# A change to a kernel

A Trainium2 kernel in Tile for eight cores. Each change is traced through the code before it is run; then its result is given, and at the end why.

## The inputs

From the reference program:

~~~python
D_MODEL = 1024
BATCH = 1
SEQ = 1024
DEPTH = 1
D_MIX = D_MODEL
GDN_HEADS = 4
GDN_HEAD_DIM = 128
GDN_WIDTH = GDN_HEADS * GDN_HEAD_DIM
POOL_WINDOWS = (2, 4, 8, 16)
POOL_GROUPS = len(POOL_WINDOWS)
POOL_WIDTH = D_MIX - GDN_WIDTH
POOL_GROUP_DIM = POOL_WIDTH // POOL_GROUPS
CONV_K = 4
CHUNK = 64
D_FF = ((8 * D_MODEL // 3 + 255) // 256) * 256
D_IN = 4 * GDN_WIDTH + 2 * GDN_HEADS + POOL_WIDTH
N_MOD = 9
EPS = 1e-6
kernel_name = "hybrid_gdn_pool_macaron_adaln"
_drawn_inputs = setup_float32
def setup_float32(seed: int = 0) -> dict:
    key = jax.random.key(0)
    ks = jax.random.split(key, 24)
    f32 = jnp.float32
    L, D = DEPTH, D_MODEL
    def nrm(k, shape, scale):
        return jax.random.normal(k, shape, f32) * scale
    def gain(k, shape):
        return 1.0 + 0.02 * jax.random.normal(k, shape, f32)
    dt = jnp.exp(jax.random.uniform(ks[11], (L, GDN_HEADS), f32, np.log(1e-3), np.log(1e-1)))
    return {
        "x": nrm(ks[0], (BATCH, SEQ, D), 1.0),
        "c": nrm(ks[1], (BATCH, D), 1.0),
        "w_ada": nrm(ks[2], (L, D, N_MOD * D), 0.5 * D ** -0.5),
        "b_ada": nrm(ks[3], (L, N_MOD * D), 0.01),
        "norm_ffn1": gain(ks[4], (L, D)),
        "ffn1_gate": nrm(ks[5], (L, D, D_FF), D ** -0.5),
        "ffn1_up": nrm(ks[6], (L, D, D_FF), D ** -0.5),
        "ffn1_down": nrm(ks[7], (L, D_FF, D), D_FF ** -0.5),
        "norm_mix": gain(ks[8], (L, D)),
        "w_in": nrm(ks[9], (L, D, D_IN), D ** -0.5),
        "conv_w": nrm(ks[10], (L, CONV_K, 3 * GDN_WIDTH), CONV_K ** -0.5),
        "a_log": jnp.log(jax.random.uniform(ks[12], (L, GDN_HEADS), f32, 1.0, 16.0)),
        "dt_bias": dt + jnp.log(-jnp.expm1(-dt)),
        "gdn_norm": gain(ks[13], (L, GDN_HEAD_DIM)),
        "pool_w": nrm(ks[14], (L, POOL_GROUPS, POOL_GROUP_DIM, POOL_GROUP_DIM), POOL_GROUP_DIM ** -0.5),
        "pool_scale": gain(ks[15], (L, POOL_WIDTH)),
        "w_out": nrm(ks[16], (L, D_MIX, D), D_MIX ** -0.5),
        "norm_ffn2": gain(ks[17], (L, D)),
        "ffn2_gate": nrm(ks[18], (L, D, D_FF), D ** -0.5),
        "ffn2_up": nrm(ks[19], (L, D, D_FF), D ** -0.5),
        "ffn2_down": nrm(ks[20], (L, D_FF, D), D_FF ** -0.5),
        "final_norm": gain(ks[21], (D,)),
    }
def setup_float32(seed=0):
    import zlib
    import numpy as np
    out = dict(_drawn_inputs(seed))
    spreads = {}
    factors = {'b_ada': 5.518,
     'norm_ffn1': 8.0,
     'norm_mix': 8.0,
     'a_log': 2.745,
     'gdn_norm': 38.744,
     'pool_scale': 28.714,
     'norm_ffn2': 40.699,
     'final_norm': 7.84}
    for name, (base, spread) in spreads.items():
        noise = np.random.default_rng([zlib.crc32(name.encode()), seed]).standard_normal(out[name].shape)
        drawn = base * np.exp(spread * noise) if base else spread * noise
        out[name] = __import__('jax').numpy.asarray(drawn.astype(out[name].dtype))
    for name, factor in factors.items():
        out[name] = (out[name] * factor).astype(out[name].dtype)
    return out
def setup_inputs():
    return {k: jnp.asarray(v).astype(jnp.bfloat16) for k, v in setup_float32(0).items()}
~~~

## The kernel

This version passes the check below. Parts that the changes do not touch are left out, as marked.

~~~python
import itertools
import math
import concourse.bass as bass
from concourse import mybir
from concourse.libnrt import PhysicalAddress, get_dma_mask_from_physical, logical_to_physical_core_id
BF = mybir.dt.bfloat16
F32 = mybir.dt.float32
I32 = mybir.dt.int32
AF = mybir.ActivationFunctionType
ALU = mybir.AluOpType
AX = mybir.AxisListType
GROUPS = [list(range(8))]
ALL = ("core_a", "core_b", "hbm")
EPS = 1e-6
HL = 16
TE = 128 + HL
OW = 1026
SENDS = ((0, 640), (640, 896), (896, OW))
COLS = [0, 320, 640, 896, 1024]
DIAGS = [t * 12 + b + h for b in (4, 8, 0) for h in range(4) for t in range(4)]
PRE = 132
KSTEPS = [[(3 * r + c, r) for r in range(7)] + ([(21, 7)] if c == 2 else []) for c in range(3)]
def input_shard_spec():
    return {"w_ada": (None, ALL, None), "c": (None, ALL)}
def kernel(tc, ins, outs):
    nc = tc.nc
    pid = nc.partition_id()
# ... lines 28 to 38 left out
def _body(tc, nc, pid, ins, outs, cp, bp, aw, ap, wp, op, pp, pq):
    def bank(name, dtype=F32):
        return pp.tile([128, 512 if dtype == F32 else 1024], dtype, tag="bank", name=name)
    def bank2(name, dtype=F32):
        return pq.tile([128, 512 if dtype == F32 else 1024], dtype, tag="bank2", name=name)
    def H(t, h):
        return t[:, h * 128:(h + 1) * 128]
    def pv(t, n):
        return t.rearrange("p (h t) -> p h t", h=n)
    def W(name, shape, dtype, offset):
        return aw.tile(shape, dtype, name=name, offset=offset)
    def P(name, shape, dtype, offset):
        return ap.tile(shape, dtype, name=name, offset=offset)
    def exchange(out, in_, **kw):
        with tc.collective(replica_groups=GROUPS, shared_outs=[out], sems=1) as cc:
            (recv,) = cc.sems
            inc = cc.remote_dma_broadcast_einops(out, in_, remote_sem=recv, **kw)
            cc.wait_inc(recv, inc, acquire=[out])
    def dep(later, earlier, sync=True):
        tc.add_manual_dep(later.ins, earlier.ins.name, mybir.DependencyInfo(
            mybir.DependencyClass.Sync if sync else mybir.DependencyClass.NoSync, mybir.DependencyReason.DATA), reason="order")
    tab = {"load": None, "users": []}
    def table(name):
        ld = nc.scalar.preload_act_table_set(name)
        for ins_ in tab["users"]:
            dep(ld, ins_, False)
        tab["load"], tab["users"] = ld, []
    def act_t(*a, **kw):
        ins_ = nc.scalar.activation(*a, **kw)
        dep(ins_, tab["load"], False)
        tab["users"].append(ins_)
        return ins_
    loads = []
    def load(out, in_, lag=3):
        ins_ = nc.sync.dma_start(out=out, in_=in_)
        if lag and len(loads) >= lag:
            dep(ins_, loads[-lag])
        loads.append(ins_)
        return ins_
    table("natural_log_exp_and_others")
    c_sb = cp.tile([128, 1], BF, name="c_sb")
    nc.sync.dma_start(out=c_sb[:], in_=ins["c"][:].rearrange("o p -> p o"))
    xt = bp.tile([128, 8 * OW], BF, name="xt", tag="xt")[:, 0:8192].rearrange("p (i d) -> p i d", d=1024)
# ... lines 82 to 87 left out
    rowa = cp.tile([128, 128], BF, name="rowa")
    nc.sync.dma_start(out=rowa[0:72, :], in_=ins["b_ada"][0].rearrange("(a p) -> a p", p=128))
    nc.sync.dma_start(out=rowa[72:80, :], in_=ins["norm_ffn1"][0].rearrange("(a p) -> a p", p=128))
    rowb = cp.tile([32, 128], BF, name="rowb")
# ... lines 92 to 96 left out
    crow = cp.tile([48, 128], BF, name="crow")
# ... lines 98 to 102 left out
    g1 = bp.tile([128, 8, 384], BF, name="g1", tag="gw")
    u1 = bp.tile([128, 8, 384], BF, name="u1", tag="uw")
# ... lines 105 to 113 left out
    alog = cp.tile([128, 4], BF, name="alog")
    nc.sync.dma_start(out=alog[:], in_=ins["a_log"][0].partition_broadcast(128))
    dtb = cp.tile([128, 4], BF, name="dtb")
# ... lines 117 to 119 left out
    wd1 = bp.tile([128, 22, 1024], BF, name="wd1", tag="wd")
# ... lines 121 to 123 left out
    pw = bp.tile([128, 4, 128], BF, name="pw")
    load(pw[:], ins["pool_w"][0].rearrange("g i o -> i g o"))
    fnb = bp.tile([128, 1024], BF, name="fnb")
    load(fnb[:], ins["final_norm"][:].partition_broadcast(128))
    wsrc = cp.tile([128, 256], BF, name="wsrc")
    nc.gpsimd.memset(wsrc[:], 0.0)
    identf = cp.tile([128, 128], F32, name="identf")
# ... lines 131 to 133 left out
    ident = cp.tile([128, 128], BF, name="ident")
# ... lines 135 to 137 left out
    epst = cp.tile([128, 1], F32, name="epst")
    nc.vector.memset(epst[:], EPS)
    qbias = cp.tile([128, 1], F32, name="qbias")
    nc.vector.memset(qbias[:], -0.5 * math.log(128.0))
    onec = cp.tile([128, 1], F32, name="onec")
    nc.vector.memset(onec[:], 1.0)
    ones = cp.tile([128, 128], BF, name="ones")
    nc.vector.memset(ones[:], 1.0)
    ce = cp.tile([128, 1], F32, name="ce")
    nc.vector.tensor_scalar(ce[:], c_sb[:], -1.0, 80.0, op0=ALU.mult, op1=ALU.min)
    act_t(ce[:], ce[:], AF.Exp)
    nc.vector.tensor_scalar(ce[:], ce[:], 1.0, None, op0=ALU.add)
    nc.vector.reciprocal(ce[:], ce[:])
    cs = cp.tile([128, 1], BF, name="cs")
    nc.vector.tensor_tensor(cs[:], ce[:], c_sb[:], op=ALU.mult)
    modc = cp.tile([128, 72], F32, name="modc")
    vec = cp.tile([128, 101], F32, name="vec")
    def modpart(lo, hi, nm, wada, base):
        n = hi - lo
        ps = bank("ps_mod" + nm)
        for j in range(n):
            nc.tensor.matmul(ps[:, j:j + 1], lhsT=wada[:, (lo + j - base) * 128:(lo + j - base + 1) * 128], rhs=cs[:],
                             start=True, stop=True)
        part = cp.tile([128, n], F32, name="mpart" + nm)
        cpy = nc.vector.tensor_copy(part[:], ps[:, 0:n])
        every = cp.tile([128, 8, n], F32, name="mevery" + nm)
        exchange(every[:], part[:], repeat="R p f -> S p R f")
        return every, cpy
    def modsum(lo, hi, every):
        i1 = nc.vector.tensor_reduce(modc[:, lo:hi], every[:].rearrange("p r f -> p f r"), axis=AX.X, op=ALU.add)
        nc.vector.tensor_tensor(modc[:, lo:hi], modc[:, lo:hi], vec[:, lo:hi], op=ALU.add)
        return i1
    sc = cp.tile([128, 3, 8], F32, name="sc")
    def scales(i, m, v):
        nc.vector.tensor_scalar(sc[:, i], modc[:, m * 8:m * 8 + 8], 1.0, None, op0=ALU.add)
        return nc.vector.tensor_tensor(sc[:, i], sc[:, i], vec[:, v:v + 8], op=ALU.mult)
    def warm(n, after=None, bk=None):
        ps = (bk or bank)("warm")
        mm = after
        for _ in range(n):
            m1 = nc.tensor.matmul(ps[:, 0:256], lhsT=ones[:], rhs=wsrc[:], start=True, stop=True)
            if mm is not None:
                dep(m1, mm, False)
            mm = m1
        return mm
    warm(22)
    everya, cpya = modpart(0, 16, "a", wadaA, 0)
    warm(6)
    for ld in early:
        dep(ld, cpya)
    pst = bank("ps_rows", BF)
    nc.tensor.transpose(pst[:, 0:80], rowa[0:80, :], ident[0:80, 0:80])
    nc.vector.tensor_copy(vec[:, 0:80], pst[:, 0:80])
    warm(8)
    ss = cp.tile([128, 8], F32, name="ss")
    sh3 = cp.tile([128, 2, 2], F32, name="sh3")
    rs = cp.tile([128, 8], F32, name="rs")
    hT = P("hT", [128, 8, 1024], BF, 0)
    last = {}
    pgs1 = [None] * 3
    def norm_half(hf):
        for i in range(hf * 4, hf * 4 + 4):
# ... lines 200 to 205 left out
            elif i % 2 == 0:
                i1 = nc.scalar.activation(junk[:], xt[:, i], AF.Square, accum_out=ss[:, i:i + 1])
                if hf == 1:
                    dep(i1, last["a"], False)
            else:
                i1 = nc.vector.scalar_tensor_tensor(junk[:], xt[:, i], 1.0, xt[:, i], op0=ALU.mult, op1=ALU.mult,
                                                    accum_out=ss[:, i:i + 1])
                if hf == 1:
                    dep(i1, last["v"], False)
            grp = {0: {1: (0, 2), 3: (2, 4)}, 1: {7: (4, 8)}}[hf].get(i)
            if grp:
                gs = slice(*grp)
                act_t(rs[:, gs], ss[:, gs], AF.Ln, scale=1.0 / 1024, bias=epst[:])
                last["rs"] = act_t(rs[:, gs], rs[:, gs], AF.Exp, scale=-0.5)
                if grp == (2, 4):
                    modsum(0, 16, everya)
                    mods_ = scales(0, 1, 72)
                for n in range(*grp):
                    i1 = nc.vector.tensor_scalar(xt[:, n], xt[:, n], rs[:, n:n + 1], None, op0=ALU.mult)
                    if grp == (2, 4):
                        dep(i1, mods_, False)
        yield
        for k in range(8):
            if hf == 1 and k == 4:
                yield
            ps = (bank2, bank)[hf]("ps_tr", BF)
            for i in range(4):
                mm = nc.tensor.transpose(ps[:, i * 128:(i + 1) * 128], xt[:, hf * 4 + i, k * 128:(k + 1) * 128], ident[:])
                if hf == 0 and last.get("g"):
                    dep(mm, last["g"], False)
            dst = hT[:, k, hf * 512:(hf + 1) * 512]
            if k in (1, 4, 7):
                last["a"] = nc.scalar.activation(dst, ps[:, 0:512], AF.Identity, scale=sc[:, 0, k:k + 1], bias=modc[:, k:k + 1])
            else:
                last["v"] = nc.vector.tensor_scalar(dst, ps[:, 0:512], sc[:, 0, k:k + 1], modc[:, k:k + 1],
                                                    op0=ALU.mult, op1=ALU.add)
            if hf == 0:
                for kk in ([k - 2] if k >= 2 else []) + ([6, 7] if k == 7 else []):
                    for c in range(3):
                        if kk == 0:
                            pgs1[c] = bank("ps_g%d" % c)
                        m1 = nc.tensor.matmul(pgs1[c][:], lhsT=g1[:, kk, c * 128:(c + 1) * 128], rhs=hT[:, kk, 0:512],
                                              start=kk == 0, stop=kk == 7)
                        dep(m1, last["g"] if kk and last.get("g") else mm, False)
                        if c == 0:
                            dep(m1, mm, False)
                        last["g"] = m1
    for _ in norm_half(0):
        pass
    lastv = last["v"]
    def gate_up(gt, ut, rhs, width, nm, place, recvs, pgs):
        hl = width - 128
        acts = [place("act%s%d" % (nm, c), [128, 8, width], BF, 16384 + c * 16 * width) for c in range(3)]
        def gate(c, hf):
            pgs[c] = bank("ps_g%d" % c)
            for k in range(8):
                nc.tensor.matmul(pgs[c][:], lhsT=gt[:, k, c * 128:(c + 1) * 128], rhs=rhs(k, hf),
                                 start=k == 0, stop=k == 7)
        def up(c, hf):
# ... lines 265 to 269 left out
            sg = wp.tile([128, 512], BF, name="sg")
# ... lines 271 to 285 left out
        with tc.collective(replica_groups=GROUPS, shared_outs=[r_[:] for r_ in recvs], sems=3) as cc:
            sems = cc.sems
            incs = []
            for c in range(3):
# ... lines 290 to 293 left out
                if c == 1:
                    cc.wait_inc(sems[0], incs[0], acquire=[recvs[0][:]])
            cc.wait_inc(sems[1], incs[1], acquire=[recvs[1][:]])
            cc.wait_inc(sems[2], incs[2], acquire=[recvs[2][:]])
    rc1 = []
    ffn1 = gate_up(g1, u1, lambda k, hf: hT[:, k, hf * 512:(hf + 1) * 512], TE, "1", P, rc1, pgs1)
# ... lines 300 to 302 left out
    nega = cp.tile([128, 4], F32, name="nega")
# ... lines 304 to 316 left out
    cw = cp.tile([128, 48], F32, name="cw")
# ... lines 318 to 322 left out
    tri = cp.tile([128, 128], BF, name="tri")
# ... lines 324 to 328 left out
    masknb = cp.tile([128, 128], BF, name="masknb")
    nc.gpsimd.tensor_copy(masknb[:], maskn[:])
    maskt = cp.tile([128, 128], F32, name="maskt")
# ... lines 332 to 343 left out
    lmask = cp.tile([128, 7, 128], BF, name="lmask")
# ... lines 345 to 347 left out
    flagt = cp.tile([128, 8], F32, name="flagt")
    nc.vector.memset(flagt[:, 0:1], 0.0)
    nc.vector.memset(flagt[:, 1:8], 1.0)
    flag = cp.tile([128, 1], F32, name="flag")
# ... lines 352 to 354 left out
    invc = cp.tile([128, 4, 128], F32, name="invc")
    flagn = cp.tile([128, 1], F32, name="flagn")
# ... lines 357 to 367 left out
    def load_win(*cols):
        for lo_, hi_ in cols:
            for k in (0, 4):
                load(win[:, k:k + 4, lo_:hi_], winv[:, k:k + 4, lo_:hi_])
    load_win((2048, 2304), (512, 768), (768, 1024), (1024, 1280), (1280, 1536))
    next(ffn1)
    xoT = op.tile([128, 8, TE], BF, name="xoT")
    hm = cp.tile([128, 2, 8], F32, name="hm")
# ... lines 376 to 379 left out
    dw = bp.tile([128, 8 * OW], BF, name="dw", tag="xt")
# ... lines 381 to 391 left out
        ps = bank2("ps_xo", BF)
# ... lines 393 to 395 left out
    ps = bank2("ps_xh", BF)
# ... lines 397 to 401 left out
    JB = [(0, 3), (3, 6), (6, 8)]
# ... lines 403 to 410 left out
    x1T = op.tile([128, 8, TE], F32, name="x1T")
# ... lines 412 to 420 left out
    everyc = cp.tile([128, 8, 32], F32, name="everyc")
    def late_mod(after):
        n = 32
        ps = bank2("ps_modc")
        for j in range(n):
            src = wadaB1[:, j * 128:(j + 1) * 128] if j < 16 else wadaB2[:, (j - 16) * 128:(j - 15) * 128]
            mm = nc.tensor.matmul(ps[:, j:j + 1], lhsT=src, rhs=cs[:], start=True, stop=True)
            dep(mm, after, False)
            after = mm
        partc = cp.tile([128, n], F32, name="partc")
        nc.vector.tensor_copy(partc[:], ps[:, 0:n])
        exchange(everyc[:], partc[:], repeat="R p f -> S p R f")
        return after
    def norm_T(xT, w, si, shift, out, nm):
        ps = bank("ps_n" + nm)
        for j0, j1 in (JB if nm == "2" else [(0, 4), (4, 6), (6, 8)]):
            sq = wp.tile([128, 512], BF, name="sqn")
            nc.scalar.activation(sq[:, 0:(j1 - j0) * w], xT[:, j0:j1].rearrange("p j t -> p (j t)"), AF.Square)
            for j in range(j0, j1):
                mm = nc.tensor.matmul(ps[:, 0:w], lhsT=ones[:], rhs=sq[:, (j - j0) * w:(j - j0 + 1) * w], start=j == 0, stop=j == 7)
            if nm == "2" and j0 == 3:
                late_mod(mm)
        last["nm"] = mm
        warm(12 if nm == "2" else 8, mm)
        rstd = op.tile([128, TE], F32, name="rstd")
        act_t(rstd[:, 0:w], ps[:, 0:w], AF.Ln, scale=1.0 / 1024, bias=epst[:])
        act_t(rstd[:, 0:w], rstd[:, 0:w], AF.Exp, scale=-0.5)
        for q in range(4):
            tmp = P("tmpn%d" % q, [128, 2, TE], F32, (20576 if nm == "2" else 32768) + 1152 * q)
            nc.vector.tensor_tensor(tmp[:, :, 0:w], xT[:, 2 * q:2 * q + 2], rstd[:, 0:w].unsqueeze(1).to_broadcast([128, 2, w]),
                                    op=ALU.mult)
            for j in range(2 * q, 2 * q + 2):
                b_ = modc[:, shift * 8 + j:shift * 8 + j + 1]
                a_ = sc[:, si, j:j + 1]
                t_ = tmp[:, j % 2, 0:w]
                if j % 2 == 0:
                    last["na"] = nc.scalar.activation(out[:, j], t_, AF.Identity, bias=b_, scale=a_)
                    tab["users"].append(last["na"])
                elif j == 7:
                    last["nv"] = nc.vector.tensor_scalar(out[:, j], t_, a_, b_, op0=ALU.mult, op1=ALU.add)
                else:
                    nc.gpsimd.tensor_scalar(out[:, j], t_, a_, b_, op0=ALU.mult, op1=ALU.add)
    h2T = op.tile([128, 8, TE], BF, name="h2T")
    norm_T(x1T, TE, 1, 3, h2T, "2")
# ... lines 465 to 468 left out
    g2 = bp.tile([128, 8, 256], BF, name="g2", tag="gw")
    u2 = bp.tile([128, 8, 256], BF, name="u2", tag="uw")
    for m in range(8):
        load(wo[:, m], wov[:, m])
    for t_, v_ in ((g2, gv2), (u2, uv2)):
        for k in range(0, 8, 4):
            load(t_[:, k:k + 4], v_[:, k:k + 4, bass.ds(pid * 256, 256)])
    wdx = bp.tile([128, 22528], BF, name="wdx", tag="wd")
# ... lines 477 to 479 left out
    for t_, v_ in ((gl, gv2), (ul, uv2)):
# ... lines 481 to 489 left out
    ps = bank2("ps_ba")
    for k in range(8):
        nc.tensor.matmul(ps[:, 0:8], lhsT=h2T[:, k, HL:TE], rhs=win[:, k, 2048:2056], start=k == 0, stop=k == 7)
    y = cp.tile([128, 8], F32, name="y")
    nc.vector.tensor_scalar(y[:, 0:4], ps[:, 0:4], -1.0, None, op0=ALU.mult)
    nc.vector.tensor_tensor(y[:, 4:8], ps[:, 4:8], dtb[:], op=ALU.add)
    ya = cp.tile([128, 8], F32, name="ya")
# ... lines 497 to 499 left out
    sp = cp.tile([128, 8], F32, name="sp")
    nc.vector.scalar_tensor_tensor(sp[:], y[:], 0.0, ya[:], op0=ALU.max, op1=ALU.add)
    gg = cp.tile([128, 4], F32, name="gg")
    nc.vector.tensor_tensor(gg[:], sp[:, 4:8], nega[:], op=ALU.mult)
    gh = cp.tile([128, 2, 4], BF, name="gh")
    nc.vector.tensor_copy(gh[:, 0], gg[:])
    nc.vector.tensor_tensor(gh[:, 1], gg[:], gh[:, 0], op=ALU.subtract)
    ghn = cp.tile([128, 2, 4], BF, name="ghn")
    nc.vector.tensor_scalar(ghn[:], gh[:], -1.0, None, op0=ALU.mult)
    table("exp_and_others")
    beta = cp.tile([128, 4], F32, name="beta")
    act_t(beta[:], sp[:, 0:4], AF.Exp, scale=-1.0)
    pre = P("pre", [128, 12, PRE], BF, 16384)
    def run(gen):
        for _ in gen:
            pass
    def project(ch, bk, ev=None):
        ps = bk("ps_pj%d" % ch)
# ... lines 518 to 523 left out
        src = ps[:, 0:2 * PRE].rearrange("p (m t) -> p m t", t=PRE)
        i1 = nc.vector.tensor_scalar(pre[:, ch:ch + 2, 0:4], src[:, :, 0:4], flag[:], None, op0=ALU.mult)
# ... lines 526 to 530 left out
    def conv(ch, bk, dst, n):
        ps = bk("ps_cv%d" % ch)
# ... lines 533 to 538 left out
        th = wp.tile([128, 512], F32, name="ri")
# ... lines 540 to 551 left out
    ps = bank2("ps_gc")
# ... lines 553 to 556 left out
    tt = cp.tile([128, 12], F32, name="tt")
    nc.vector.tensor_copy(tt[:, 0:8], ps[:, 0:8])
    nc.vector.tensor_tensor(tt[:, 8:12], tt[:, 4:8], tt[:, 0:4], op=ALU.subtract)
    et = cp.tile([128, 12], F32, name="et")
    bege = cp.tile([128, 4], F32, name="bege")
    decn = P("decn", [128, 512], BF, 21600)
    M = P("M", [128, 512], BF, 37376)
    Lm = P("Lm", [128, 6, 512], BF, 30208)
    L6 = P("L6", [128, 512], BF, 36352)
    def LV(b):
        return L6 if b == 6 else Lm[:, b]
    kd = P("kd", [128, 4, 128], BF, 38400)
    ruw = P("ruw", [128, 4, 256], BF, 39424)
    brk2 = cp.tile([128, 4], F32, name="brk2")
    rk2 = cp.tile([128, 4], F32, name="rk2")
    ssk = cp.tile([128, 4], F32, name="ssk")
# ... lines 573 to 575 left out
    for p in range(2):
# ... lines 577 to 585 left out
        sq = wp.tile([128, 256], BF, name="sqk")
# ... lines 587 to 599 left out
    etb = cp.tile([128, 4], BF, name="etb")
    def level(b, p, eng):
        return eng.tensor_tensor(pv(LV(b)[:, p * 256:(p + 1) * 256], 2), pv(M[:, p * 256:(p + 1) * 256], 2),
                                 lmask[:, b].unsqueeze(1).to_broadcast([128, 2, 128]), op=ALU.mult)
    vchain = [None]
    def vq(ins_):
        if vchain[0] is not None:
            dep(ins_, vchain[0], False)
        vchain[0] = ins_
        return ins_
    def invert_ssk(p):
        h2 = slice(2 * p, 2 * p + 2)
        dep(vq(nc.vector.tensor_scalar(ssk[:, h2], psG[p][:, 256:258], 4.0 * EPS, None, op0=ALU.add)), actd[p])
        vq(nc.vector.reciprocal(rk2[:, h2], ssk[:, h2]))
        vq(nc.vector.tensor_tensor(brk2[:, h2], rk2[:, h2], beta[:, h2], op=ALU.mult))
    def matrix(p):
        for m in range(2):
            h = 2 * p + m
            vq(nc.vector.scalar_tensor_tensor(H(M, h), H(psG[p], m), brk2[:, h:h + 1], H(decn, h), op0=ALU.mult, op1=ALU.mult))
    psl = [None, None]
    def first(p):
        vq(level(0, p, nc.vector))
        psl[p] = bank("ps_L0", BF)
        for m in range(2):
            nc.tensor.transpose(H(psl[p], m), H(Lm[:, 0], 2 * p + m), ident[:])
    def start_dt(p):
        DT[p] = wp.tile([128, 256], BF, name="DT%d" % p)
        return vq(nc.vector.tensor_tensor(pv(DT[p][:], 2), idb, pv(psl[p][:, 0:256], 2), op=ALU.subtract))
    def start_dn(p):
        Dn[p] = wp.tile([128, 256], BF, name="Dn%d" % p)
        return vq(nc.vector.tensor_tensor(pv(Dn[p][:], 2), idb, pv(Lm[:, 0, p * 256:(p + 1) * 256], 2), op=ALU.subtract))
# ... lines 631 to 651 left out
    later = []
    def flush(n, after):
        for o_, i_, s_ in later[:n]:
            dep(nc.vector.tensor_scalar(o_, i_, s_, None, op0=ALU.mult), after, False)
        del later[:n]
# ... lines 657 to 659 left out
        ps = bank2("ps_kn", BF)
# ... lines 661 to 669 left out
    rka = cp.tile([128, 4], F32, name="rka")
    def g_values():
        rkb = cp.tile([128, 4], F32, name="rkb")
# ... lines 673 to 678 left out
        ps = bank2("ps_vn", BF)
# ... lines 680 to 688 left out
    def g_last():
        ps = bank2("ps_L6", BF)
        for h in range(4):
            mm = nc.tensor.transpose(H(ps, h), H(L6, h), ident[:])
            if h < 3:
                yield mm
        nc.vector.tensor_scalar(L6T[0:64, :].rearrange("p (h t) -> p h t", t=128)[:, :, 64:128],
                                ps[0:64, 0:512].rearrange("p (h t) -> p h t", t=128)[:, :, 64:128], -1.0, None, op0=ALU.mult)
        yield mm
# ... lines 698 to 702 left out
    def g_pool(q):
        ps = bank2("ps_p")
# ... lines 705 to 714 left out
        yield mm
    def pool_sums(q, after, sync=False):
        g0 = 2 * q
        i1 = nc.gpsimd.tensor_scalar(pT[:, g0:g0 + 2, 0:HL], pT[:, g0:g0 + 2, 0:HL], flag[:], 0.0, op0=ALU.mult, op1=ALU.add)
        dep(i1, after, sync)
        cur = pT
        lo = 0
# ... lines 722 to 738 left out
    def g_decay():
        ps = bank2("ps_dT", BF)
        for h in range(4):
            mm = nc.tensor.transpose(H(ps, h), H(decn, h), ident[:])
            if h < 3:
                yield mm
        nc.vector.tensor_tensor(pv(dect[:], 4), pv(ps[:, 0:512], 4), ident[:].unsqueeze(1).to_broadcast([128, 4, 128]), op=ALU.add)
        yield mm
    cdi = P("cdi", [128, 4, 128], BF, 23648)
    for h in range(4):
        i1 = nc.gpsimd.tensor_scalar(cdi[:, h], ident[:], et[:, 4 + h:5 + h], 0.0, op0=ALU.mult, op1=ALU.add)
        dep(i1, lastl, False)
    def side():
        yield from g_keys()
        for p in range(2):
            yield from conv(8 + 2 * p, bank2, vS[:, p * 256:(p + 1) * 256], 2)
        yield from g_pool(0)
        yield from g_last()
        yield from g_values()
        yield from g_pool(1)
        yield from project(0, bank2)
        yield from project(2, bank2)
    fill = side()
    chain = [None]
    def seq(mm):
        if chain[0] is not None:
            dep(mm, chain[0], False)
        chain[0] = mm
    def pump(n):
        for _ in range(n):
            mm = next(fill, None)
            if mm is not None:
                seq(mm)
    u = op.tile([128, 4, 128], BF, name="u")
    wn = op.tile([128, 4, 128], BF, name="wn")
    send1 = op.tile([128, 8, 192], BF, name="send1")
    s1v = send1[:].rearrange("p (h t) c -> p h t c", t=2)
    YG = op.tile([128, 2, 512], BF, name="YG")
    V = P("V", [128, 4, 128], BF, 33280)
    evac = (nc.scalar.copy, nc.vector.tensor_copy)
    def y_step(b):
# ... lines 780 to 786 left out
        for p in range(2):
            Y = wp.tile([128, 256], BF, name="Y%d" % p)
# ... lines 789 to 791 left out
    def half(t, b, odd):
        return t.rearrange("p (n two s) -> p n two s", two=2, s=1 << b)[:, :, odd, :]
    def packed(t, b):
        return t.rearrange("p (n s) -> p n s", s=1 << b)
    def dt_step(pd, p, m, Y, b, start, stop):
        o_ = packed(pd[:, m * 64:(m + 1) * 64], b)
        if p == 1:
            seq(nc.tensor.matmul(o_, lhsT=ident[:], rhs=half(H(DT[p], m), b, 1), start=start, stop=False))
        seq(nc.tensor.matmul(o_, lhsT=H(Dn[p], m), rhs=half(H(Y, m), b, 1), start=start and p == 0, stop=stop))
    def dt_new(pd, p, b):
        new = half(DT[p][:], b, 1)
        if p == 0:
            return nc.vector.tensor_tensor(new, packed(pd[:, 0:128], b), new, op=ALU.add)
        return nc.scalar.copy(new, packed(pd[:, 0:128], b))
# ... lines 806 to 831 left out
        ps = bank("ps_YG")
# ... lines 833 to 839 left out
        ps = bank("ps_V")
# ... lines 841 to 849 left out
    cc = cm.__enter__()
# ... lines 851 to 879 left out
    for mm in g_decay():
        seq(mm)
    mix = op.tile([128, 8, 128], BF, name="mix")
    gcol = cp.tile([128, 1], F32, name="gcol")
    nc.vector.tensor_scalar(gcol[:], vec[:, 100:101], 0.5, None, op0=ALU.mult)
    wps = []
    WB = [(0, 4), (4, 6), (6, 8)]
    def w_part(ms, b, after=None):
        for m in ms:
            for d in range(*WB[b]):
                mm = nc.tensor.matmul(H(wps[b], d - WB[b][0]), lhsT=wo[:, m, d * 128:(d + 1) * 128], rhs=mix[:, m],
                                      start=(d == WB[b][0] and m == 4), stop=(d == WB[b][1] - 1 and m == 3))
                if after is not None:
                    dep(mm, after, False)
                    after = mm
        return mm
# ... lines 896 to 899 left out
    def z_part(m, after, k0, n=4):
        for k in range(k0, k0 + n):
            mm = nc.tensor.matmul(H(pz, m), lhsT=win[:, k, 1536 + m * 128:1536 + (m + 1) * 128],
                                  rhs=h2T[:, k, HL:TE], start=(m == 0 and k == 0), stop=(m == 3 and k == 7))
            dep(mm, after, False)
            after = mm
        if m == 3 and k0 == 4:
            th = wp.tile([128, 512], F32, name="ri")
            act_t(th[:], pz[:], AF.Tanh, scale=0.5)
            nc.vector.scalar_tensor_tensor(zg[:], th[:], 1.0, pz[:], op0=ALU.add, op1=ALU.mult)
        return after
    def q_part(after, n):
        for h in range(4):
            if n == 0:
                mm = nc.tensor.matmul(H(psq, h), lhsT=ident[:], rhs=H(qdT, h), start=h == 0, stop=False)
            else:
                mm = nc.tensor.matmul(H(psq, h), lhsT=wn[:, h], rhs=H(inT, h), start=False, stop=h == 3)
            dep(mm, after, False)
            after = mm
        if n == 1:
            nc.vector.tensor_copy(qp[:], psq[:])
        return after
    def pool_part(after):
        ps = bank("ps_pw")
        for g in range(4):
            mm = nc.tensor.matmul(H(ps, g), lhsT=pw[:, g], rhs=pld[:, g], start=g == 0, stop=g == 3)
            dep(mm, after, False)
            after = mm
        for g in range(4):
            nc.vector.tensor_scalar(mix[:, 4 + g], H(ps, g), vec[:, 96 + g:97 + g], None, op0=ALU.mult)
        return after
    S = P("S", [128, 8, 64], BF, 30208)
# ... lines 932 to 934 left out
    c456 = P("c456", [128, 192], BF, 32128)
    cc.wait_inc(sem1, inc1, acquire=[recv1[:]])
    def RT(c):
        return recv1[:, c, 0:128]
    def RB(c):
        return recv1[:, c, 128:192]
    def apply(out, lt, rhs, add, start=True, stop=True):
        seq(nc.tensor.matmul(out, lhsT=ident[:], rhs=add, start=start, stop=False))
        seq(nc.tensor.matmul(out, lhsT=lt, rhs=rhs, start=False, stop=stop))
    def zf(m, k0):
        chain[0] = z_part(m, chain[0], k0)
    qconv = itertools.chain(*[conv(2 * p, bank2, qS[:, p * 256:(p + 1) * 256], 2) for p in range(2)])
    def qf(n):
        for _ in range(n):
            mm = next(qconv, None)
            if mm is not None:
                seq(mm)
# ... lines 952 to 958 left out
    ps = bank("ps_S")
# ... lines 960 to 962 left out
    ps = bank("ps_S")
    apply(ps[:, 0:64], RT(2), S[:, 2], RB(2))
    nc.vector.tensor_copy(S[:, 3], ps[:, 0:64])
    ps = bank("ps_C")
# ... lines 967 to 972 left out
    ps = bank("ps_S")
    apply(ps[:, 0:64], RT(3), S[:, 3], RB(3))
    dep(q0, nc.vector.tensor_copy(S[:, 4], ps[:, 0:64]), False)
    ps = bank("ps_C")
# ... lines 977 to 980 left out
    ps = bank("ps_S")
# ... lines 982 to 1016 left out
    chain[0] = pool_part(chain[0])
    cc.wait_inc(sem2, inc2, acquire=[recv2[:]])
    cm.__exit__(None, None, None)
    epsq = cp.tile([128, 1], F32, name="epsq")
    nc.vector.memset(epsq[:], 512.0 * EPS * EPS)
    og = wp.tile([128, 512], F32, name="ri")
# ... lines 1023 to 1027 left out
    for p in range(2):
# ... lines 1029 to 1036 left out
        sq[p] = wp.tile([128, 256], BF, name="sqk")
# ... lines 1038 to 1040 left out
    for p in range(2):
        pp_ = slice(p * 256, (p + 1) * 256)
        ps = bank("ps_on")
        seq(nc.tensor.matmul(ps[:, 0:256], lhsT=ones[:], rhs=sqq[:, pp_], start=True, stop=False))
        seq(nc.tensor.matmul(ps[:, 0:256], lhsT=ones[:], rhs=sq[p][:], start=False, stop=True))
        ro = P("ro%d" % p, [128, 256], F32, 39424 + 1024 * p)
        act_t(ro[:], ps[:, 0:256], AF.Ln, scale=1.0 / 128, bias=epsq[:])
        act_t(ro[:], ro[:], AF.Exp, scale=-0.5)
        nc.vector.scalar_tensor_tensor(og[:, pp_], pso[p][:, 0:256], gcol[:], zg[:, pp_], op0=ALU.mult, op1=ALU.mult)
        lastmix = nc.vector.tensor_tensor(mix[:, 2 * p:2 * p + 2].rearrange("p h t -> p (h t)"), og[:, pp_], ro[:], op=ALU.mult)
    dep(modsum(40, 72, everyc), lastmix, False)
    scales(2, 7, 88)
    oall = bp.tile([128, 8 * OW], BF, name="oall", tag="xt")[:].rearrange("p (r d) -> p r d", d=OW)
    hall = [W("hall%d" % q, [128, 8, 512], BF, 8192 * q) for q in range(2)]
    cm = tc.collective(replica_groups=GROUPS, shared_outs=[hall[0][:], hall[1][:]], sems=2)
    cc = cm.__enter__()
    mm = chain[0]
    for b in (1, 2):
        mm = w_part((4, 5, 6, 7), b, mm)
    for b in range(3):
        mm = w_part((0, 1), b, mm)
    x2T = P("x2T", [128, 8, 128], F32, 16384)
    for b in (0, 2, 1):
        mm = w_part((2, 3), b, mm)
        for d in range(*WB[b]):
            po = H(wps[b], d - WB[b][0])
            if b == 2:
                t_ = P("x2s%d" % d, [128, 128], F32, 23552 + 512 * d)
                nc.scalar.activation(t_[:], po, AF.Identity, scale=modc[:, 40 + d:41 + d])
                nc.gpsimd.tensor_tensor(x2T[:, d], t_[:], x1T[:, d, HL:TE], op=ALU.add)
            else:
                nc.vector.scalar_tensor_tensor(x2T[:, d], po, modc[:, 40 + d:41 + d], x1T[:, d, HL:TE],
                                               op0=ALU.mult, op1=ALU.add)
    warm(5, mm)
    h3 = P("h3", [128, 8, 128], BF, 20480)
    norm_T(x2T, 128, 2, 6, h3, "3")
    x2n = P("x2n", [128, 1024], F32, 22528)
    for q in range(2):
        ps = bank("ps_x2")
        for k in range(4):
            mm = nc.tensor.transpose(H(ps, k), x2T[:, 4 * q + k], identf[:])
            dep(mm, last["nm"], False)
        dep(nc.scalar.copy(x2n[:, q * 512:(q + 1) * 512], ps[:]), last["na"], False)
    hinc = [cc.remote_dma_broadcast_einops(hall[q][:], h3[:, 4 * q:4 * q + 4].rearrange("p k t -> p (k t)"),
                                           remote_sem=cc.sems[q], repeat="R p f -> S p R f") for q in range(2)]
    for q in range(2):
        cc.wait_inc(cc.sems[q], hinc[q], acquire=[hall[q][:]])
    cm.__exit__(None, None, None)
    table("silu_and_others")
    actl = P("actl", [128, 6, 128], BF, 40960)
    lps = {}
    nmm = 0
    for nm, wt, bk in (("g", gl, bank), ("u", ul, bank2)):
        for b, n in ((0, 4), (1, 2)):
            ps = lps[nm, b] = bk("ps_l" + nm)
            for m in range(n):
                for k in range(8):
# ... lines 1098 to 1103 left out
    for b, n in ((0, 4), (1, 2)):
        sg = wp.tile([128, 512], BF, name="sg")
        act_t(sg[:, 0:n * 128], lps["g", b][:, 0:n * 128], AF.Silu)
        nc.vector.tensor_tensor(actl[:, 4 * b:4 * b + n].rearrange("p m t -> p (m t)"), sg[:, 0:n * 128],
                                lps["u", b][:, 0:n * 128], op=ALU.mult)
    nc.vector.tensor_scalar(hm[:, 1], modc[:, 64:72], 0.5, None, op0=ALU.mult)
    m8d = P("m8d", [128, 8, 128], BF, 26624)
    for k in range(8):
        dep(nc.vector.tensor_scalar(m8d[:, k], ident[:], hm[:, 1, k:k + 1], None, op0=ALU.mult), last["nv"], False)
    m8b = P("m8b", [128, 1024], F32, 28672)
    for q in range(2):
        ps = bank("ps_m8")
        nc.tensor.matmul(ps[:], lhsT=ones[:], rhs=m8d[:, 4 * q:4 * q + 4].rearrange("p k t -> p (k t)"),
                         start=True, stop=True)
        nc.vector.tensor_copy(m8b[:, q * 512:(q + 1) * 512], ps[:])
    wdb = W("wdb", [128, 12, 1024], BF, 16384)
    for n, g in enumerate([8, 10, 12, 14, 1, 3, 5, 7, 9, 11, 13, 15]):
        wrow[g] = wdb[:, n]
# ... lines 1122 to 1124 left out
    hv = [h_[:].rearrange("p r (k t) -> p r k t", t=128) for h_ in hall]
    dep(nc.gpsimd.memset(oall.rearrange("p r d -> p (r d)").bitcast(F32), 0.0), gatemm)
    act2 = [P("act2%d" % c, [128, 8, 128], BF, 32768 + 2048 * c) for c in range(2)]
    rc2 = [P("rc2%d" % c, [128, 8, 128], BF, 36864 + 2048 * c) for c in range(2)]
    cm = tc.collective(replica_groups=GROUPS, shared_outs=[rc2[0][:], rc2[1][:], oall], sems=3)
    cc = cm.__enter__()
    sems = cc.sems
    incs = []
    for c in range(2):
        for hf in range(2):
# ... lines 1135 to 1139 left out
            sg = wp.tile([128, 512], BF, name="sg")
            act_t(sg[:], pg[:], AF.Silu)
            nc.vector.tensor_tensor(act2[c][:, 4 * hf:4 * hf + 4].rearrange("p s t -> p (s t)"), sg[:], pu[:], op=ALU.mult)
        incs.append(cc.remote_dma_broadcast_einops(rc2[c][:], act2[c][:], remote_sem=sems[c], rearrange="R p S f -> S p R f"))
    for c in range(2):
        cc.wait_inc(sems[c], incs[c], acquire=[rc2[c][:]])
    table("natural_log_exp_and_others")
    def route(arm, src, dst):
        base = arm.logical - arm.logical % 8
        a, b = (logical_to_physical_core_id(base + r, arm.node_id_4) for r in (src, dst))
        return PhysicalAddress.from_phys(b, node_id=arm.node_id_4), get_dma_mask_from_physical(a, b)
    def to_rank0(dst, src, sem):
        for arm in tc.SwitchCoreId([mybir.EngineType.Pool]):
            me = arm.logical % 8
            if me:
                to, mask = route(arm, me, 0)
                cc.remote_dma(dst(me), src, remote_sem=sem, pid=to.pnc, routing_id=to.rid, dma_engine_mask=mask)
    yps = [bank("ps_y%d" % q) for q in range(4)]
    s2 = cp.tile([128, 4], F32, name="s2")
    x3 = P("x3", [128, 1024], F32, 8192)
    x3g = P("x3g", [128, OW], BF, 12288)
    st0 = [(actl[:, i_], 16 + i_) for i_ in range(6)] + [(rc2[0][:, r], 2 * r) for r in range(8)]
    st1 = [(rc2[1][:, r], 2 * r + 1) for r in range(8)]
    prev = None
    for q, a in ((0, 0), (1, 0), (0, 1), (1, 1), (2, 0), (2, 1), (3, 0), (3, 1)):
# ... lines 1165 to 1173 left out
        if a == 0:
            continue
        nc.vector.tensor_tensor(x3[:, qs], yq, m8b[:, qs], op=ALU.mult)
        nc.vector.tensor_tensor(x3[:, qs], x3[:, qs], x2n[:, qs], op=ALU.add)
        junk = bank2("junk2")
        nc.scalar.activation(junk[:, 0:wq], x3[:, qs], AF.Square, accum_out=s2[:, q:q + 1])
        nc.vector.tensor_tensor(x3g[:, qs], x3[:, qs], fnb[:, qs], op=ALU.mult)
    rf = x3g[:, 1024:OW].bitcast(F32)
    nc.vector.tensor_reduce(rf, s2[:], axis=AX.X, op=ALU.add)
    act_t(rf, rf, AF.Ln, scale=1.0 / 1024, bias=epst[:])
    act_t(rf, rf, AF.Exp, scale=-0.5)
    for lo, hi in SENDS:
        to_rank0(lambda me: oall[:, me, lo:hi].bitcast(F32), x3g[:, lo:hi].bitcast(F32), sems[2])
    for arm in tc.SwitchCoreId([mybir.EngineType.Pool]):
        if arm.logical % 8 == 0:
            total = len(SENDS) * sum(bin(route(arm, r, 0)[1]).count("1") for r in range(1, 8))
            cc.wait_inc(sems[2], total, acquire=[oall])
    cm.__exit__(None, None, None)
    ov = outs[0][0].rearrange("(r p) d -> p r d", p=128)
    fo = P("fo", [128, 8, 1024], BF, 16384)
    nc.vector.tensor_scalar(fo[:, 0], x3g[:, 0:1024], rf, None, op0=ALU.mult)
    nc.sync.dma_start(out=ov[:, 0], in_=fo[:, 0])
    for r in range(1, 8):
        nc.vector.tensor_scalar(fo[:, r], oall[:, r, 0:1024], oall[:, r, 1024:OW].bitcast(F32), None, op0=ALU.mult)
        nc.sync.dma_start(out=ov[:, r], in_=fo[:, r])
~~~

## The check

Each version is built for the chip and then run in the instruction-level simulator with its race detector on. The run must end, and the outputs must be finite and agree with the reference within bounds. A version can fail by a data race, a semaphore race, a deadlock, NaN or inf, wrong values, a read of memory that it has not written, or a refusal by the build. The simulator fills memory that was never written with NaN and refuses most reads of bytes that still belong to an earlier tile. Tile gives a tile its slot at its first write; tiles of one tag take their slots in the order in which the code first writes them, while other ready work may be reordered; a deadlock over slots is found when the kernel is built. The race detector takes semaphore waits and drains, with what follows from them, as order. Queue order serves between TensorE's matmuls and transposes, except in the row-tile case below; on another engine it does not order a compute instruction's write after an earlier compute instruction's read, whatever the distance. It also counts as data races, when nothing orders them, two engines on one PSUM bank and 32-partition quadrant, reads included; two matmuls from different row tiles of one tiling mode into one bank and quadrant; and two Pool instructions in which different Q7 cores both read or both write the same 16 partitions, the cores being counted from each operand's start partition. A wait on an engine's compute instruction covers its earlier compute instructions. Most reads of SBUF or PSUM bytes last written under another tensor's name are refused, padding included.

## Change 1, to the kernel above

~~~diff
--- before.py
+++ after.py
@@ -168,9 +168,9 @@
         nc.vector.tensor_tensor(modc[:, lo:hi], modc[:, lo:hi], vec[:, lo:hi], op=ALU.add)
         return i1
     sc = cp.tile([128, 3, 8], F32, name="sc")
-    def scales(i, m, v):
-        nc.vector.tensor_scalar(sc[:, i], modc[:, m * 8:m * 8 + 8], 1.0, None, op0=ALU.add)
-        return nc.vector.tensor_tensor(sc[:, i], sc[:, i], vec[:, v:v + 8], op=ALU.mult)
+    def scales(i, m, v, eng=nc.vector):
+        eng.tensor_scalar(sc[:, i], modc[:, m * 8:m * 8 + 8], 1.0, 0.0, op0=ALU.add, op1=ALU.add)
+        return eng.tensor_tensor(sc[:, i], sc[:, i], vec[:, v:v + 8], op=ALU.mult)
     def warm(n, after=None, bk=None):
         ps = (bk or bank)("warm")
         mm = after
@@ -188,7 +188,7 @@
     pst = bank("ps_rows", BF)
     nc.tensor.transpose(pst[:, 0:80], rowa[0:80, :], ident[0:80, 0:80])
     nc.vector.tensor_copy(vec[:, 0:80], pst[:, 0:80])
-    warm(8)
+    warm(18)
     ss = cp.tile([128, 8], F32, name="ss")
     sh3 = cp.tile([128, 2, 2], F32, name="sh3")
     rs = cp.tile([128, 8], F32, name="rs")
@@ -219,11 +219,9 @@
                 last["rs"] = act_t(rs[:, gs], rs[:, gs], AF.Exp, scale=-0.5)
                 if grp == (2, 4):
                     modsum(0, 16, everya)
-                    mods_ = scales(0, 1, 72)
+                    scales(0, 1, 72, nc.gpsimd)
                 for n in range(*grp):
                     i1 = nc.vector.tensor_scalar(xt[:, n], xt[:, n], rs[:, n:n + 1], None, op0=ALU.mult)
-                    if grp == (2, 4):
-                        dep(i1, mods_, False)
         yield
         for k in range(8):
             if hf == 1 and k == 4:
@@ -240,6 +238,8 @@
                 last["v"] = nc.vector.tensor_scalar(dst, ps[:, 0:512], sc[:, 0, k:k + 1], modc[:, k:k + 1],
                                                     op0=ALU.mult, op1=ALU.add)
             if hf == 0:
+                if k == 2:
+                    mm = warm(3, mm)
                 for kk in ([k - 2] if k >= 2 else []) + ([6, 7] if k == 7 else []):
                     for c in range(3):
                         if kk == 0:
@@ -441,7 +441,7 @@
             if nm == "2" and j0 == 3:
                 late_mod(mm)
         last["nm"] = mm
-        warm(12 if nm == "2" else 8, mm)
+        warm(12, mm) if nm == "2" else warm(4, m8_part(mm))
         rstd = op.tile([128, TE], F32, name="rstd")
         act_t(rstd[:, 0:w], ps[:, 0:w], AF.Ln, scale=1.0 / 1024, bias=epst[:])
         act_t(rstd[:, 0:w], rstd[:, 0:w], AF.Exp, scale=-0.5)
@@ -1050,6 +1050,22 @@
         lastmix = nc.vector.tensor_tensor(mix[:, 2 * p:2 * p + 2].rearrange("p h t -> p (h t)"), og[:, pp_], ro[:], op=ALU.mult)
     dep(modsum(40, 72, everyc), lastmix, False)
     scales(2, 7, 88)
+    nc.vector.tensor_scalar(hm[:, 1], modc[:, 64:72], 0.5, None, op0=ALU.mult)
+    m8d = P("m8d", [128, 8, 128], BF, 26624)
+    for k in range(8):
+        nc.gpsimd.tensor_scalar(m8d[:, k], ident[:], hm[:, 1, k:k + 1], 0.0, op0=ALU.mult, op1=ALU.add)
+    m8b = P("m8b", [128, 1024], F32, 28672)
+    def m8_part(after):
+        banks = []
+        for q in range(2):
+            ps = bank("ps_m8")
+            mm = nc.tensor.matmul(ps[:], lhsT=ones[:], rhs=m8d[:, 4 * q:4 * q + 4].rearrange("p k t -> p (k t)"),
+                                  start=True, stop=True)
+            dep(mm, after, False)
+            after = mm
+            banks.append(ps)
+        last["m8"] = banks
+        return after
     oall = bp.tile([128, 8 * OW], BF, name="oall", tag="xt")[:].rearrange("p (r d) -> p r d", d=OW)
     hall = [W("hall%d" % q, [128, 8, 512], BF, 8192 * q) for q in range(2)]
     cm = tc.collective(replica_groups=GROUPS, shared_outs=[hall[0][:], hall[1][:]], sems=2)
@@ -1074,6 +1090,8 @@
     warm(5, mm)
     h3 = P("h3", [128, 8, 128], BF, 20480)
     norm_T(x2T, 128, 2, 6, h3, "3")
+    for q in range(2):
+        dep(nc.vector.tensor_copy(m8b[:, q * 512:(q + 1) * 512], last["m8"][q][:]), last["nv"], False)
     x2n = P("x2n", [128, 1024], F32, 22528)
     for q in range(2):
         ps = bank("ps_x2")
@@ -1106,16 +1124,6 @@
         act_t(sg[:, 0:n * 128], lps["g", b][:, 0:n * 128], AF.Silu)
         nc.vector.tensor_tensor(actl[:, 4 * b:4 * b + n].rearrange("p m t -> p (m t)"), sg[:, 0:n * 128],
                                 lps["u", b][:, 0:n * 128], op=ALU.mult)
-    nc.vector.tensor_scalar(hm[:, 1], modc[:, 64:72], 0.5, None, op0=ALU.mult)
-    m8d = P("m8d", [128, 8, 128], BF, 26624)
-    for k in range(8):
-        dep(nc.vector.tensor_scalar(m8d[:, k], ident[:], hm[:, 1, k:k + 1], None, op0=ALU.mult), last["nv"], False)
-    m8b = P("m8b", [128, 1024], F32, 28672)
-    for q in range(2):
-        ps = bank("ps_m8")
-        nc.tensor.matmul(ps[:], lhsT=ones[:], rhs=m8d[:, 4 * q:4 * q + 4].rearrange("p k t -> p (k t)"),
-                         start=True, stop=True)
-        nc.vector.tensor_copy(m8b[:, q * 512:(q + 1) * 512], ps[:])
     wdb = W("wdb", [128, 12, 1024], BF, 16384)
     for n, g in enumerate([8, 10, 12, 14, 1, 3, 5, 7, 9, 11, 13, 15]):
         wrow[g] = wdb[:, n]
@@ -1148,14 +1156,9 @@
         base = arm.logical - arm.logical % 8
         a, b = (logical_to_physical_core_id(base + r, arm.node_id_4) for r in (src, dst))
         return PhysicalAddress.from_phys(b, node_id=arm.node_id_4), get_dma_mask_from_physical(a, b)
-    def to_rank0(dst, src, sem):
-        for arm in tc.SwitchCoreId([mybir.EngineType.Pool]):
-            me = arm.logical % 8
-            if me:
-                to, mask = route(arm, me, 0)
-                cc.remote_dma(dst(me), src, remote_sem=sem, pid=to.pnc, routing_id=to.rid, dma_engine_mask=mask)
     yps = [bank("ps_y%d" % q) for q in range(4)]
-    s2 = cp.tile([128, 4], F32, name="s2")
+    s2 = cp.tile([128, 5], F32, name="s2")
+    part = s2[:, 4:5]
     x3 = P("x3", [128, 1024], F32, 8192)
     x3g = P("x3g", [128, OW], BF, 12288)
     st0 = [(actl[:, i_], 16 + i_) for i_ in range(6)] + [(rc2[0][:, r], 2 * r) for r in range(8)]
@@ -1178,14 +1181,20 @@
         junk = bank2("junk2")
         nc.scalar.activation(junk[:, 0:wq], x3[:, qs], AF.Square, accum_out=s2[:, q:q + 1])
         nc.vector.tensor_tensor(x3g[:, qs], x3[:, qs], fnb[:, qs], op=ALU.mult)
+        if q == 2:
+            nc.vector.tensor_reduce(part, s2[:, 0:3], axis=AX.X, op=ALU.add)
+            nc.vector.tensor_scalar(part, part, 1.0 / 1024, EPS, op0=ALU.mult, op1=ALU.add)
     rf = x3g[:, 1024:OW].bitcast(F32)
-    nc.vector.tensor_reduce(rf, s2[:], axis=AX.X, op=ALU.add)
-    act_t(rf, rf, AF.Ln, scale=1.0 / 1024, bias=epst[:])
+    act_t(rf, s2[:, 3:4], AF.Ln, scale=1.0 / 1024, bias=part)
     act_t(rf, rf, AF.Exp, scale=-0.5)
-    for lo, hi in SENDS:
-        to_rank0(lambda me: oall[:, me, lo:hi].bitcast(F32), x3g[:, lo:hi].bitcast(F32), sems[2])
     for arm in tc.SwitchCoreId([mybir.EngineType.Pool]):
-        if arm.logical % 8 == 0:
+        me = arm.logical % 8
+        if me:
+            to, mask = route(arm, me, 0)
+            for lo, hi in SENDS:
+                cc.remote_dma(oall[:, me, lo:hi].bitcast(F32), x3g[:, lo:hi].bitcast(F32), remote_sem=sems[2],
+                              pid=to.pnc, routing_id=to.rid, dma_engine_mask=mask)
+        else:
             total = len(SENDS) * sum(bin(route(arm, r, 0)[1]).count("1") for r in range(1, 8))
             cc.wait_inc(sems[2], total, acquire=[oall])
     cm.__exit__(None, None, None)
@@ -1194,5 +1203,6 @@
     nc.vector.tensor_scalar(fo[:, 0], x3g[:, 0:1024], rf, None, op0=ALU.mult)
     nc.sync.dma_start(out=ov[:, 0], in_=fo[:, 0])
     for r in range(1, 8):
-        nc.vector.tensor_scalar(fo[:, r], oall[:, r, 0:1024], oall[:, r, 1024:OW].bitcast(F32), None, op0=ALU.mult)
-        nc.sync.dma_start(out=ov[:, r], in_=fo[:, r])
+        for lo, hi in ((0, 512), (512, 1024)) if r == 1 else ((0, 1024),):
+            nc.vector.tensor_scalar(fo[:, r, lo:hi], oall[:, r, lo:hi], oall[:, r, 1024:OW].bitcast(F32), None, op0=ALU.mult)
+            nc.sync.dma_start(out=ov[:, r, lo:hi], in_=fo[:, r, lo:hi])
~~~

### Trace

1. The hunks, in order.
 - `scales` gains `eng` and a second op (`0.0`, add); it touches `sc`, `modc`, `vec`.
 - `warm(8)` becomes `warm(18)`: one "bank" tile.
 - `norm_half` calls `scales(0, 1, 72, nc.gpsimd)`, drops the NoSync edges to `mods_`, and adds `warm(3, mm)` at k == 2.
 - `norm_T`: for "3", `warm(4, m8_part(mm))` replaces `warm(8, mm)`.
 - After `scales(2, 7, 88)`: `hm[:, 1]`, `m8d` (pool P, offset 26624) on GpSimd, `m8b` (offset 28672), and `m8_part` with two "bank" tiles.
 - After `norm_T(x2T, ...)`: two copies into `m8b`. The old block is removed.
 - `to_rank0` is folded into the last `SwitchCoreId`; `s2` gets a fifth column; the `Ln` takes `part` as bias.
 - Row 1 of the output is split into two halves.

2. `scales` on GpSimd. Operands `sc[:, 0]`, `modc[:, 8:16]`, `vec[:, 72:80]` are SBUF tiles from `cp`, so the Trainium skill's PSUM page, which bars GpSimd from PSUM, is respected. All operands start at partition 0, so each Q7 core reads and writes its own 16 partitions. The second instruction reads what the same core wrote, and `sc` is declared, so Tile sees the dependency. `x*1` is not altered by adding 0.0. The removed edges were NoSync ordering only; the readers of `sc` still depend on it by data. Legal.

3. The warm-up matmuls. `warm(3, mm)` takes a "bank" tile at k == 2, just before kk == 0 makes `pgs1[0..2]`. Its source, `ones` and `wsrc`, is written early. Nothing reads the tile, so it is released when its third matmul ends. Its first matmul waits on `mm`, the k == 2 transpose, which lies in `bank2`. No edge from that transpose back to the tile is printed. This closes.

4. `m8_part` as a name. `norm_T` is called for "2" before `m8_part` exists, but the conditional expression evaluates only `warm(12, mm)` there. For "3" the function is defined. `hm` is made long before. Python raises nothing.

5. PSUM of `m8_part`. For "3" the order in tag "bank" is `ps_n3`, `ps_m8`, `ps_m8`, `warm`, then `ps_x2` twice. The copies out of `ps_m8` wait on `last["nv"]`, which needs `rstd`, which reads `ps_n3`. None of these needs the `warm` tile. Each matmul writes 512 fp32 columns, one bank. The count of slots is in lines left out, but no cycle arises through the copies.

6. Bytes of `m8d`. `[128, 8, 128]` BF is 2048 bytes per partition: 26624 to 28672. Which other P tiles, between the new writes and the new read, lie there? `x2T` is 4096 bytes, 16384 to 20480. `h3` is 20480 to 22528. `x2n` is 22528 to 26624. `tmpn` for "3" starts at 32768. There remain the tiles of the b == 2 pass: `t_ = P("x2s%d" % d, [128, 128], F32, 23552 + 512 * d)`.

7. That loop by hand. `WB[2]` is `(6, 8)`, so d = 6 and 7.
 - d = 6: 23552 + 3072 = 26624, 512 bytes, up to 27136.
 - d = 7: 23552 + 3584 = 27136, up to 27648.
 Both lie inside `m8d`: the first over `m8d[:, 0:2]` (256 bytes each), the second over `m8d[:, 2:4]`. Before the change `m8d` was made after these tiles were consumed; now it is made before them.

8. Is `m8d` still needed when `x2s6` is first written? Its readers are the two matmuls in `m8_part`, `rhs=m8d[:, 4 * q:4 * q + 4]`. They run with `dep(mm, after, False)`, where `after` is the last norm matmul of "3". That matmul reads `sq` of `x2T[:, 6:8]`, from the last group `(6, 8)`. `x2T[:, 6]` is written by `nc.gpsimd.tensor_tensor(x2T[:, d], t_[:], ...)`, which reads `x2s6`. So the readers of `m8d` come after `x2s6` has been written and read.

9. Could the slots resolve the overlap? A tile gets its place at its first write, which must wait until the earlier owner of the bytes is released, after all of its accessors. The wait chain is: `x2s6` first write, on release of `m8d`, on the `m8_part` matmuls, on the last norm matmul, on `x2T[:, 6:8]`, on `x2s6`. It is a cycle.

10. Could `x2s6` get the bytes first? Its activation needs `modc[:, 46:47]`, from the same `modsum(40, 72, everyc)`, plus the `wps[2]` sums, whose last matmuls follow `lastmix` and eight matmuls of b == 0. The first `m8d` write needs after `modsum` only the small op on `hm[:, 1]`, and comes earlier in the code. `m8d` therefore takes the bytes first in the expected schedule. If ownership did not hold back the write, `x2s6` would overwrite `m8d[:, 0:4]` and the matmul would read bytes last written under another name, which is refused. Only the reversed slot order escapes.

11. `m8b`, 28672 to 32768. `S` (30208 to 31232) and `c456` (32128 to 32512) lie inside it, but their readers precede `mix`, and the copies follow `last["nv"]`. `fo` (16384 to 32768) comes after the last use of `m8b`. This closes.

12. The tail. `part` is written from `s2[:, 0:3]` after q == 2, and the `Ln` computes `s2[3]/1024 + (sum/1024 + EPS)`, the same value as before. `bias=part` is an SBUF fp32 `[128, 1]` column. The wait count still has `len(SENDS)` messages for each of seven senders, each sent once. The halves 0:512 and 512:1024 cover row 1. No fault.

13. Weighing. The one fault is the placement of `m8d` under `x2s6` and `x2s7`. With `m8d` first, the wait for its bytes closes a cycle when the kernel is built; a refused read is the second possibility, if ownership does not hold the write back. The forecast is a deadlock over slots.

Verdict before the run: it deadlocks (chance of passing: 5 in 100).

### Result

The version deadlocked.

~~~text
concourse.bass_interp.DeadlockException: Deadlock detected!
Tile x2s6_1999 (needed by I-2000, InstActivation from kernel.py::1085) is waiting for a slot of tag 'offset=26624 bytes=512 bufs=1 align_bytes=32' of pool 'arena_p' (bufs=1); live tiles on the bytes of that tag's free slots: m8d_1935.
If tiles on the same bytes must be live at the same time, give one of them other bytes, for example with offset= or a larger ring window.
Core 0, ins I-2001, InstTensorTensor from kernel.py::1086 deadlocked waiting for instruction I-2000, InstActivation from kernel.py::1085 to complete in instruction I-2001
Core 0, ins I-2003, InstActivation from kernel.py::1085 deadlocked waiting for instruction I-2000, InstActivation from kernel.py::1085 to start in instruction I-2003
Core 0, ins I-2004, InstTensorTensor from kernel.py::1086 deadlocked waiting for instruction I-2003, InstActivation from kernel.py::1085 to complete in instruction I-2004
Core 0, ins I-2030, InstActivation from kernel.py::438 deadlocked waiting for instruction I-2001, InstTensorTensor from kernel.py::1086 to complete in instruction I-2030
Core 0, ins I-2030, InstActivation from kernel.py::438 deadlocked waiting for instruction I-2004, InstTensorTensor from kernel.py::1086 to complete in instruction I-2030
Core 0, ins I-2031, InstMatmult from kernel.py::440 deadlocked waiting for instruction I-2030, InstActivation from kernel.py::438 to complete in instruction I-2031
Core 0, ins I-2032, InstMatmult from kernel.py::440 deadlocked waiting for instruction I-2030, InstActivation from kernel.py::438 to complete in instruction I-2032
Core 0, ins I-2032, InstMatmult from kernel.py::440 deadlocked waiting for instruction I-2031, InstMatmult from kernel.py::440 to start in instruction I-2032
Core 0, ins I-2034, InstMatmult from kernel.py::1062 deadlocked waiting for instruction I-2032, InstMatmult from kernel.py::440 to start in instruction I-2034
Core 0, ins I-2036, InstMatmult from kernel.py::1062 dead
~~~

## Trying a fix

Steps 7 to 9 found it: the message's x2s6_1999, at offset 26624 for I-2000, waits for m8d_1935. I-2031 and I-2032 are norm matmuls ahead of its readers. Bytes 23552 to 24576, inside the later x2n, separate both scratch tiles from m8d.

~~~diff
--- before.py
+++ after.py
@@ -1082,5 +1082,5 @@
             po = H(wps[b], d - WB[b][0])
             if b == 2:
-                t_ = P("x2s%d" % d, [128, 128], F32, 23552 + 512 * d)
+                t_ = P("x2s%d" % d, [128, 128], F32, 20480 + 512 * d)
                 nc.scalar.activation(t_[:], po, AF.Identity, scale=modc[:, 40 + d:41 + d])
                 nc.gpsimd.tensor_tensor(x2T[:, d], t_[:], x1T[:, d, HL:TE], op=ALU.add)
~~~

x2s6 takes 23552 to 24064 and x2s7 24064 to 24576, clear of x2T, h3, m8d and m8b. x2n overlaps them, but its writes follow the norm, which already needs both consumed. Earlier tiles there, cdi included, have their uses before this pass. In PSUM, ps_n3, two ps_m8 and warm make four live banks, as many as yps holds. A second fault in the tail or in left-out lines remains possible but unlikely. Chance of passing: 88 in 100.

The patched version passed the check.

The run confirms that moving both scratch tiles to 23552 to 24576 closes the deadlock and that it hid no second fault; the patched version was not run on a chip. The patch cures the fault and gives up nothing of the change: `x2n` is already written after both are consumed. That "cdi included" is done by then rests on left-out lines. Likely `m8d` could move instead, to 37376 to 39424, past `tmpn3`.

## Why change 1 failed

The rule, from the checker's message: a tile's first write waits while a live tile holds its bytes. Of overlapping tiles placed by offset, Tile keeps the first writes in program order. The wait closes a cycle when any use of the holder needs that write. In the passing kernel the `m8d` block stands after the `x2s` tiles are consumed, so it never holds those bytes early.

On a chip. The build stops while the instructions are being ordered, so no program exists and nothing reaches a chip.

The trace in hindsight. The forecast was right, and by the real cause; steps 7, 8 and 9 decided it.

Step 2 is false in "`x*1` is not altered by adding 0.0": the first op is `op0=ALU.add` with 1.0, so the value is `modc + 1.0 + 0.0`. The conclusion stands.

The message settles the doubts of steps 10 and 13: `m8d` held the bytes first, and the result was a wait, with no refused read. The reversed order that step 10 leaves open could not occur, since the code writes `m8d` first.

Step 10 is false in the range it names: by step 7, `x2s6` lies over `m8d[:, 0:2]` alone, and `x2s7` over `m8d[:, 2:4]`. The forecast does not rest on it.

Step 11 omits `Lm`, 30208 to 36352, which also overlaps `m8b`, and its claim on readers of `S` rests partly on left-out lines; the patched version passes with the same `m8b` overlap. Step 5 left the slot count of "bank" open; the patched version passes with the same bank tiles.

To carry over. When a tile at a fixed offset is moved earlier, list every tile whose bytes meet it between the new first write and the last read, including offsets computed in a loop. Then check whether any use of the moved tile depends on any of them.
